# A change to a kernel

A Trainium2 kernel in Tile for eight cores. Each change is traced through the code before it is run; then its result is given, and at the end why.

## The inputs

From the reference program:

~~~python
D_MODEL = 1024
BATCH = 1
SEQ = 256
DEPTH = 2
CTX_LEN = 256
GRID_W = 64
EPS = 1e-6
NEG = -1e30
LB_FLOOR = 1e-30
ML_HEADS = 4
ML_HD = 96
ML_W = ML_HEADS * ML_HD
ML_CHUNK = 64
M_INIT = -1e30
HG_HEADS = 4
HG_DV = 64
HG_DK = 128
HG_W = HG_HEADS * HG_DV
HG_FW = HG_HEADS * HG_DK
HG_CHUNK = 32
DA_HEADS = 4
DA_HD = 48
DA_VD = 2 * DA_HD
DA_W = DA_HEADS * DA_VD
Q_BLOCK = 128
ROPE_BASE = 10000.0
D_MIX = ML_W + HG_W + DA_W
D_FF = ((8 * D_MODEL + 3 * 256 - 1) // (3 * 256)) * 256
IN_SIZES = (ML_W, ML_W, ML_W, ML_W, 2 * ML_HEADS, 2 * ML_HEADS,
            HG_FW, 2 * HG_FW, HG_W, HG_W,
            2 * DA_HEADS * DA_HD, 2 * DA_HEADS * DA_HD, DA_W)
D_IN = sum(IN_SIZES)
kernel_name = 'hybrid_mlstm_hgrn2_diffattn_dit_block'
_drawn_inputs = setup_float32
def setup_float32(seed: int = 0) -> dict:
    key = jax.random.key(0)
    ks = jax.random.split(key, 24)
    f32 = jnp.float32
    L = DEPTH
    D = D_MODEL
    def nrm(k, shape, s):
        return s * jax.random.normal(k, shape, f32)
    return {
        'x': nrm(ks[0], (BATCH, SEQ, D), 1.0),
        'c': nrm(ks[1], (BATCH, D), 1.0),
        'ctx': nrm(ks[2], (BATCH, CTX_LEN, D), 1.0),
        'c_ctx': nrm(ks[3], (D,), 1.0),
        'w_ada': nrm(ks[4], (L, D, 6 * D), 0.5 * D ** -0.5),
        'b_ada': nrm(ks[5], (L, 6 * D), 0.02),
        'g_pre_mix': 1.0 + nrm(ks[6], (L, D), 0.1),
        'g_post_mix': 1.0 + nrm(ks[7], (L, D), 0.1),
        'g_pre_ffn': 1.0 + nrm(ks[8], (L, D), 0.1),
        'g_post_ffn': 1.0 + nrm(ks[9], (L, D), 0.1),
        'w_in': nrm(ks[10], (L, D, D_IN), D ** -0.5),
        'b_in': nrm(ks[11], (L, D_IN), 0.02),
        'w_out': nrm(ks[12], (L, D_MIX, D), D_MIX ** -0.5),
        'ml_f_bias': jnp.linspace(3.0, 6.0, 2 * ML_HEADS, dtype=f32)[None] + nrm(ks[13], (L, 2 * ML_HEADS), 0.1),
        'ml_norm': 1.0 + nrm(ks[14], (L, ML_W), 0.1),
        'hg_lb': nrm(ks[15], (L, 2 * HG_FW), 1.0),
        'hg_norm': 1.0 + nrm(ks[16], (L, HG_W), 0.1),
        'da_lambda': nrm(ks[17], (L, 4, DA_HD), 0.1),
        'da_norm': 1.0 + nrm(ks[18], (L, DA_VD), 0.1),
        'w_ffn_gate': nrm(ks[19], (L, D, D_FF), D ** -0.5),
        'w_ffn_up': nrm(ks[20], (L, D, D_FF), D ** -0.5),
        'w_ffn_down': nrm(ks[21], (L, D_FF, D), D_FF ** -0.5),
    }
def setup_float32(seed=0):
    import zlib
    import numpy as np
    out = dict(_drawn_inputs(seed))
    spreads = {}
    factors = {}
    for name, (base, spread) in spreads.items():
        noise = np.random.default_rng([zlib.crc32(name.encode()), seed]).standard_normal(out[name].shape)
        drawn = base * np.exp(spread * noise) if base else spread * noise
        out[name] = jnp.asarray(drawn.astype(out[name].dtype))
    for name, factor in factors.items():
        out[name] = (out[name] * factor).astype(out[name].dtype)
    return out
def setup_inputs():
    return {k: jnp.asarray(v).astype(jnp.bfloat16) for k, v in setup_float32(0).items()}
~~~

## The kernel

This version passes the check below. Parts that the changes do not touch are left out, as marked.

~~~python
import math
import numpy as np
import ml_dtypes
import concourse.bass as bass
import concourse.tile as tile
from concourse import mybir
from concourse.kernels.custom_comms.mesh import (
    tile_mesh_allgather_device,
    tile_mesh_alltoall_device,
)
BF = mybir.dt.bfloat16
F32 = mybir.dt.float32
I8 = mybir.dt.int8
A = mybir.AluOpType
AF = mybir.ActivationFunctionType
AX = mybir.AxisListType
GROUPS = [list(range(8))]
EPS = 1e-6
NEG = -1e30
EXP_SET = "natural_log_exp_and_others"
SILU_SET = "silu_and_others"
CLAMP = -43.0
LN_S = -57.0 * math.log(2.0)
O_MQ, O_MK, O_MV, O_MO = 0, 384, 768, 1152
O_I, O_F = 1536, 1544
O_HQ, O_HF, O_HI, O_HG = 1552, 2064, 3088, 3344
O_DQ, O_DK, O_DV = 3600, 3984, 4368
LEVELS = (1, 2, 4, 8, 16, 32, 64)
C_MK, C_DK, C_MQ, C_DQ, C_HQ = 0, 96, 192, 288, 384
C_F, C_T, C_OG = 512, 768, 1028
N_WIN = 1188
T_MV, T_G, T_HI, T_DV = 0, 96, 100, 164
def input_shard_spec():
    full = ("core_a", "core_b", "hbm")
    return {
        "w_ada": (None, None, full),
        "b_ada": (None, full),
        "w_ffn_gate": (None, None, full),
        "w_ffn_up": (None, None, full),
        "w_ffn_down": (None, full, None),
    }
# ... lines 42 to 83 left out
def kernel(tc, ins, outs):
    nc = tc.nc
    V, S, G, PE, SP = nc.vector, nc.scalar, nc.gpsimd, nc.tensor, nc.sync
    out = outs[0]
    K = _consts()
# ... lines 89 to 96 left out
    with (
        tc.sbuf_pool(name="pers", bufs=1) as pers,
        tc.sbuf_pool(name="work", bufs=2) as work,
        tc.psum_pool(name="p_att", bufs=3) as p_att,
        tc.psum_pool(name="p_hg", bufs=2) as p_hg,
        tc.psum_pool(name="p_g", bufs=2) as p_g,
        tc.psum_pool(name="p_sm", bufs=1) as p_sm,
    ):
        cnt = [0]
        def T(shape, dt=F32, name=None):
            cnt[0] += 1
            nm = (name or "t") + str(cnt[0])
            return pers.tile(shape, dt, name=nm, tag=nm)
        def W(shape, dt, tag, bufs=None):
            cnt[0] += 1
            kw = {} if bufs is None else {"bufs": bufs}
            return work.tile(shape, dt, name=tag + str(cnt[0]), tag=tag, **kw)
        def PB(pool, shape, dt=F32):
            cnt[0] += 1
            return pool.tile(shape, dt, name="ps" + str(cnt[0]), tag=pool.name)
        turn = [0]
        def PS(shape, dt=F32):
            turn[0] += 1
            return PB((p_att, p_hg, p_g, p_att)[turn[0] % 4], shape, dt)
        def PT(shape, dt=BF):
            return PB(p_sm, shape, dt)
        S.preload_act_table_set(EXP_SET)
        wada = [pers.tile([128, 8, 768], BF, name="wada0", tag="ffn"), None]
# ... lines 125 to 132 left out
        R_ADA = 64
# ... lines 134 to 142 left out
        def warm(lhsT, n, rhs=None):
            ps = PS([128, 512])
            r = ident[:].unsqueeze(1).to_broadcast([128, 4, 128]) if rhs is None else rhs
            for _ in range(n):
                PE.matmul(ps[:, 0:r.free_size()], lhsT=lhsT, rhs=r, start=True, stop=True)
# ... lines 148 to 150 left out
        def win_seg(l, c, n, src):
            SP.dma_start(out=win[l][:, :, c:c + n], in_=ins["w_in"][l].rearrange("(k p) c -> p k c", p=128)[:, :, src])
        SEGS = dict(mv=(C_T + T_MV, 96, O_MV), hi=(C_T + T_HI, 64, O_HI), dv=(C_T + T_DV, 96, O_DV),
                    f0=(C_F, 128, O_HF), f1=(C_F + 128, 128, O_HF + 512), mk=(C_MK, 96, O_MK), mq=(C_MQ, 96, O_MQ), hq=(C_HQ, 128, O_HQ),
                    dk=(C_DK, 96, O_DK), dq=(C_DQ, 96, O_DQ), mo=(C_OG, 96, O_MO), hg=(C_OG + 96, 64, O_HG))
        def load_win(l, names, after=None):
            for nm in names:
                c, n, o = SEGS[nm]
                if after is not None:
                    G.tensor_copy(out=win[l][0:1, 0, c:c + 1], in_=after)
                win_seg(l, c, n, ds(sp_h * n + o, n))
        def load_wif(l):
            SP.dma_start(out=wif[:, l], in_=ins["w_in"][l].rearrange("(k p) c -> p k c", p=128)[:, :, O_I:O_I + 16])
        def win_gates(l):
            d = win[l]
            wv = wif[:, l].rearrange("p k (x q) -> p k x q", x=2)
            V.tensor_copy(out=d[:, :, C_T + T_G:C_T + T_G + 4:2], in_=wv[:, :, :, ds((1 - v_g) * 4 + v_h, 1)].rearrange("p k x q -> p k (x q)"))
            V.tensor_copy(out=d[:, :, C_T + T_G + 1:C_T + T_G + 4:2], in_=wv[:, :, :, ds(v_pid, 1)].rearrange("p k x q -> p k (x q)"))
        WIN_0 = ("mv", "hi")
        WIN_1 = ("dv", "f0", "f1", "mk", "mq", "hq", "dk", "dq", "mo", "hg")
        WIN_A = ("mv", "hi", "dv", "dk", "dq", "mk", "mq", "hq")
        WIN_B = ("mo", "hg", "f0", "f1")
        load_wif(0)
        load_win(0, WIN_0)
        BM, BD, BH, BV, BI, BFB, NB = 0, 384, 672, 1056, 1184, 1200, 1208
# ... lines 176 to 179 left out
        brow_all = pers.tile([1, 2, 4752], BF, name="brow_all", tag="wa")
# ... lines 181 to 183 left out
        def load_wout(l, after=None):
            w = ins["w_out"][l]
            wout.append(pers.tile([128, 4, 2, 1024], BF, name="wout%d" % l, tag="wout"))
# ... lines 187 to 195 left out
        def load_ffn(l, after=None):
            ffn = pers.tile([128, 2 * 8 * 352 + 3 * 1024], BF, name="ffn%d" % l, tag="ffn")
# ... lines 198 to 206 left out
            SP.dma_start(out=wd[l][0:96, 2, :], in_=ins["w_ffn_down"][l, 256:352])
        p_c = PT([128, 16])
        PE.transpose(p_c[:], crow[:], ident[0:16, 0:16])
        cv = T([128, 16], F32, "cv")
# ... lines 211 to 217 left out
        cols = T([128, 76], F32, "cols")
        p_rows = PT([128, 76])
        PE.transpose(p_rows[:], rows[0:76, :], ident[0:76, 0:76])
        V.tensor_copy(out=cols[:], in_=p_rows[:])
# ... lines 222 to 225 left out
        def ada(l, then=None):
            ps = PT([128, 6, 2], F32)
            for j in range(6):
                for k in range(8):
# ... lines 230 to 297 left out
                else:
                    S.activation(out=dst, in_=src, func=AF.Identity,
                                 scale=mod0["a1"][:, k, sec:sec + 1], bias=mod0["s1"][:, k, sec:sec + 1])
        ones_bf = T([128, 128], BF, "ones")
        V.memset(ones_bf[:], 1.0)
        ones_f = T([128, 128], F32, "onesf")
        G.memset(ones_f[:], 1.0)
        ident_f = T([128, 128], F32, "identf")
        G.tensor_copy(out=ident_f[:], in_=ident[:])
        neg_i = T([128, 128], BF, "negi")
        V.tensor_scalar(out=neg_i[:], in0=ident[:], scalar1=-1.0, scalar2=None, op0=A.mult)
        mm = T([128, 2, 128], F32, "mm")
        G.tensor_tensor(out=mm[:], in0=tri[:, 0:2, :], in1=ident_f[:].unsqueeze(1).to_broadcast([128, 2, 128]), op=A.add)
        G.tensor_scalar(out=mm[:], in0=mm[:], scalar1=-1.0, scalar2=-NEG, op0=A.add, op1=A.mult)
        for l in range(2):
            for c, o, x, n in ((BM, 0, 4, 96), (BH, O_HQ, 3, 128), (BV, O_HI, 2, 64), (BD, O_DQ, 3, 96)):
                src = brow_all[:, l, o:o + 4 * x * n].rearrange("a (x h n) -> a x h n", x=x, h=4)
                G.tensor_copy(out=brow[:, l, c:c + x * n].rearrange("a (x n) -> a x n", x=x),
                              in_=src[:, :, ds(g_h, 1), :].rearrange("a x h n -> a x (h n)"))
        G.tensor_copy(out=brow[:, :, BI:BI + 16], in_=brow_all[:, :, O_I:O_I + 16])
        trow = T([1, 2, 260], BF, "trow")
        frow = T([1, 2, 2], BF, "frow")
        orow = T([1, 2, 160], BF, "orow")
        G.tensor_copy(out=trow[:, :, T_MV:T_MV + 96], in_=brow[:, :, BM + 192:BM + 288])
        G.tensor_copy(out=trow[:, :, T_HI:T_HI + 64], in_=brow[:, :, BV:BV + 64])
        G.tensor_copy(out=trow[:, :, T_DV:T_DV + 96], in_=brow[:, :, BD + 192:BD + 288])
        G.tensor_copy(out=orow[:, :, 0:96], in_=brow[:, :, BM + 288:BM + 384])
        G.tensor_copy(out=orow[:, :, 96:160], in_=brow[:, :, BV + 64:BV + 128])
        bi = brow[:, :, BI:BI + 16].rearrange("a l (x q) -> a l x q", x=2)
        fb = brow[:, :, BFB:BFB + 8]
        for d, q in ((0, (1 - g_g) * 4 + g_h), (1, g_pid)):
            G.tensor_copy(out=trow[:, :, T_G + d:T_G + 4:2], in_=bi[:, :, :, ds(q, 1)].rearrange("a l x q -> a l (x q)"))
            G.tensor_copy(out=frow[:, :, d:d + 1], in_=fb[:, :, ds(q, 1)])
        p_b = PS([128, 2, 5])
        V.memset(p_b[:], 0.0)
        for l in range(2):
            for i, (o, n) in enumerate(((BM + 96, 96), (BD + 96, 96), (BM, 96), (BH, 128), (BD, 96))):
                PE.matmul(p_b[0:n, l, i:i + 1], lhsT=brow[:, l, o:o + n], rhs=ones_bf[0:1, 0:1], start=True, stop=True)
        bcols = T([128, 2, 5], F32, "bcols")
        V.tensor_copy(out=bcols[:], in_=p_b[:])
        wada[1] = pers.tile([128, 8, 768], BF, name="wada1", tag="wa")
        SP.dma_start(out=wada[1][:], in_=ins["w_ada"][1].rearrange("(k p) c -> p k c", p=128))
        load_wout(0)
        load_ffn(0)
        gain = T([128, 2, 256], F32, "gain")
        neglam = T([128, 2], F32, "neglam")
        lam_init = [0.8 - 0.6 * math.exp(-0.3 * l) for l in range(2)]
        def small_rows():
            for l in range(2):
                G.dma_start(out=lbrow[0:1, l], in_=ins["hg_lb"][l].rearrange("(d h p) -> h d p", d=2, h=4)[ds(g_h, 1)])
            G.dma_start(out=grow[0:1, :, 0:96], in_=ins["ml_norm"][:, ds(g_h * 96, 96)].unsqueeze(0))
            G.dma_start(out=grow[0:1, :, 96:160], in_=ins["hg_norm"][:, ds(g_h * 64, 64)].unsqueeze(0))
            G.dma_start(out=grow[0:1, :, 160:256], in_=ins["da_norm"][:, :].unsqueeze(0))
            G.dma_start(out=lrow[:], in_=ins["da_lambda"][:, :, :].unsqueeze(0))
            p_gn = PT([128, 512], F32)
            PE.matmul(p_gn[:], lhsT=ones_bf[0:1, :], rhs=grow[:].rearrange("a l c -> a (l c)"), start=True, stop=True)
            V.tensor_copy(out=gain[:].rearrange("p l c -> p (l c)"), in_=p_gn[:])
            lprod = W([1, 2, 2, 48], F32, "ta")
            lv = lrow[:].rearrange("a l (u w) d -> a l u w d", w=2)
            for l in range(2):
                V.tensor_tensor(out=lprod[:, l], in0=lv[:, l, :, 0, :], in1=lv[:, l, :, 1, :], op=A.mult)
            lsum = T([1, 4], F32, "lsum")
            V.reduce_sum(out=lsum[:], in_=lprod[:].rearrange("a l u d -> a (l u) d"), axis=AX.X)
            S.activation(out=lsum[:], in_=lsum[:], func=AF.Exp)
            lam_r = T([1, 2], F32, "lamr")
            V.tensor_tensor(out=lam_r[:], in0=lsum[:, 0:4:2], in1=lsum[:, 1:4:2], op=A.subtract)
            for l in range(2):
                V.tensor_scalar(out=lam_r[:, l:l + 1], in0=lam_r[:, l:l + 1], scalar1=lam_init[l], scalar2=None, op0=A.add)
            p_l = PT([128, 2], F32)
            PE.matmul(p_l[:], lhsT=ones_f[0:1, :], rhs=lam_r[:], start=True, stop=True)
            V.tensor_scalar(out=neglam[:], in0=p_l[:], scalar1=-1.0, scalar2=None, op0=A.mult)
            for l in range(2):
                V.tensor_scalar(out=gain[:, l, 160:256], in0=gain[:, l, 160:256], scalar1=1.0 - lam_init[l], scalar2=None, op0=A.mult)
        neg_row = T([1, 128], BF, "negrow")
        V.memset(neg_row[:], -1.0)
        def lower_bounds():
            p = PT([128, 256], F32)
            PE.matmul(p[:], lhsT=ones_bf[0:1, :], rhs=lbrow[:, 1].rearrange("a d c -> a (d c)"), start=True, stop=False)
            PE.matmul(p[:], lhsT=neg_row[:], rhs=lbrow[:, 0].rearrange("a d c -> a (d c)"), start=False, stop=True)
            o = T([128, 2, 256], F32, "lbo")
            e = W([128, 256], F32, "ta")
            d = W([128, 256], F32, "tb")
            V.tensor_copy(out=d[:], in_=p[:])
            S.activation(out=e[:], in_=d[:], func=AF.Abs)
            S.activation(out=e[:], in_=e[:], func=AF.Exp, scale=-1.0)
            S.activation(out=e[:], in_=e[:], func=AF.Ln, bias=1.0)
            V.scalar_tensor_tensor(out=o[:, 0], in0=d[:], scalar=0.0, in1=e[:], op0=A.min, op1=A.subtract)
            S.activation(out=o[:, 0], in_=o[:, 0], func=AF.Exp)
            V.tensor_scalar(out=o[:, 0], in0=o[:, 0], scalar1=1e-30, scalar2=None, op0=A.max)
            V.scalar_tensor_tensor(out=o[:, 1], in0=d[:], scalar=0.0, in1=e[:], op0=A.max, op1=A.add)
            V.tensor_scalar(out=o[:, 1], in0=o[:, 1], scalar1=-1.0, scalar2=LN_S, op0=A.mult, op1=A.add)
            v = o[:].rearrange("p x (d c) -> p x d c", d=2)
            return v[:, 0], v[:, 1]
        ysends = [T([128, 8, 2, 32], BF, "ysend"), T([128, 8, 2, 32], BF, "ysend")]
        for t in ysends:
            G.memset(t[:], 0.0)
        lbs = {}
        def rstd_cols(dst, src, n):
            S.activation(out=dst, in_=src, func=AF.Ln, scale=1.0 / n, bias=eps_t[:])
            S.activation(out=dst, in_=dst, func=AF.Exp, scale=-0.5)
        xres = T([128, 8, 2, 32], F32, "xres")
        ENG = {mybir.EngineType.PE, mybir.EngineType.DVE, mybir.EngineType.Activation}
        def bsum(sq):
            pss = PB(p_sm, [128, 32])
            for k in range(8):
                PE.matmul(pss[:], lhsT=ones_bf[:], rhs=sq[:, k, :], start=(k == 0), stop=(k == 7))
            return pss
        def bsum_rstd(pss):
            r = W([128, 32], F32, "rstdw", 3)
            S.activation(out=r[:], in_=pss[:], func=AF.Ln, scale=1.0 / 1024, bias=eps_t[:])
            S.activation(out=r[:], in_=r[:], func=AF.Exp, scale=-0.5)
            return r[:].unsqueeze(1).to_broadcast([128, 8, 32])
        def sec(m, i):
            return m[:, :, i].unsqueeze(2).to_broadcast([128, 8, 32])
        def chain(z, gg, a, s, i, dst, n_warm=0):
            pz = PB(p_g, [128, 8, 32])
            z(pz)
            yield
            sq = W([128, 8, 32], BF, "sq", 2)
            S.activation(out=sq[:], in_=pz[:], func=AF.Square)
            zg = W([128, 8, 32], F32, "zg2", 2)
            V.tensor_tensor(out=zg[:], in0=pz[:], in1=sec(gg, i), op=A.mult)
            pss = bsum(sq)
            yield
            r = bsum_rstd(pss)
            V.tensor_tensor(out=zg[:], in0=zg[:], in1=r, op=A.mult)
            V.tensor_tensor(out=xres[:, :, i, :], in0=xres[:, :, i, :], in1=zg[:], op=A.add)
            if a is None:
                return
            yield
            sq = W([128, 8, 32], BF, "sq", 2)
            S.activation(out=sq[:], in_=xres[:, :, i, :], func=AF.Square)
            xg = W([128, 8, 32], F32, "zg2", 2)
            V.tensor_tensor(out=xg[:], in0=xres[:, :, i, :], in1=sec(a, i), op=A.mult)
            pss = bsum(sq)
            if n_warm:
                warm(ident[:], 6, flat3(sq[:]))
            yield
            r = bsum_rstd(pss)
            V.tensor_tensor(out=xg[:], in0=xg[:], in1=r, op=A.mult)
            h = W([128, 8, 32], BF, "h2")
            V.tensor_tensor(out=h[:], in0=xg[:], in1=sec(s, i), op=A.add)
            if n_warm:
                warm(ident[:], max(0, n_warm - 6), flat3(h[:]))
            tile_mesh_allgather_device(tc, flat4(dst[:]), flat3(h[:]), "R p f -> S p R f", replica_groups=GROUPS)
            yield
        def run(*gens):
            for g in gens:
                for _ in g:
                    pass
        flat3 = lambda ap: ap.rearrange("p k t -> p (k t)")
        flat4 = lambda ap: ap.rearrange("p r k t -> p r (k t)")
        halls = {}
        def out_proj(l, i, ymix):
            m = mods[l]
            def z(pz):
                for j in range(8):
                    for x in range(8):
                        PE.matmul(pz[:, j, :], lhsT=wout[l][:, x // 2, x % 2, j * 128:j * 128 + 128], rhs=ymix[:, x // 2, x % 2, :],
                                  start=(x == 0), stop=(x == 7))
            halls[i] = W([128, 8, 8, 32], BF, ("q0", "q3")[i], 1)
            return chain(z, m["gg1"], m["a2"], m["s2"], i, halls[i], 14 if l == 1 else 6 * (1 - i))
        def ffn_steps(l, i):
# ... lines 461 to 466 left out
            def gate_up(f):
                fw = 128 if f < 2 else 96
                pgus[f] = PB(p_att, [128, 2, 256])
                for x, wt in enumerate((wg[l], wu[l])):
                    for k in range(8):
                        PE.matmul(pgus[f][0:fw, x, :], lhsT=wt[:, k, f * 128:f * 128 + fw], rhs=hall[:, :, k, :], start=(k == 0), stop=(k == 7))
# ... lines 473 to 484 left out
            def silu_post(f):
                fw = 128 if f < 2 else 96
                if l == 0:
                    V.tensor_tensor(out=sgs[f], in0=sgs[f], in1=pgus[f][0:fw, 0, :], op=A.mult)
                V.tensor_tensor(out=act[0:fw, f, :], in0=sgs[f], in1=pgus[f][0:fw, 1, :], op=A.mult)
            zs = W([128, 8, 8, 32], BF, ("q1", "q4")[i], 1)
            pds = []
            def down(jj, q, fs):
                j = 2 * jj + q
                for f in fs:
                    fw = 128 if f < 2 else 96
                    PE.matmul(pds[jj][:, q, :], lhsT=wd[l][0:fw, f, j * 128:j * 128 + 128], rhs=act[0:fw, f, :], start=(f == 0), stop=(f == 2))
            def down_start():
                pds.extend(PB(p, [128, 2, 256]) for p in (p_hg, p_hg, p_g, p_att))
                for jj in range(4):
                    down(jj, 0, (0, 1))
# ... lines 501 to 508 left out
            def send():
                zr = zrs[i] = W([128, 8, 8, 32], BF, ("q2", "q5")[i], 1)
                if l == 1:
                    tc.keep_in_program_order(S.preload_act_table_set(EXP_SET))
                    warm(ident[:], 12, zs[:, :, 7, :])
                tile_mesh_alltoall_device(tc, flat4(zr[:]), flat4(zs[:]), replica_groups=GROUPS)
            return gate_up, silu_pre, silu_post, down_start, down_end, send, zs
        def ffn(l, i):
            gu, pre, post, start, end, send, _ = ffn_steps(l, i)
            gu(0), pre(0), gu(1), pre(1), post(0), gu(2), pre(2), post(1), post(2)
            start()
            for jj in range(4):
                end(jj)
            send()
        zrs = {}
        def ffn_out(l, i):
            def z(pz):
                for r in range(8):
                    PE.matmul(flat3(pz[:]), lhsT=ident[:], rhs=flat3(zrs[i][:, r]), start=(r == 0), stop=(r == 7))
            if l == 1:
                return chain(z, mods[l]["gg2"], None, None, i, None)
            halls[i] = W([128, 8, 8, 32], BF, ("q0", "q3")[i], 1)
            return chain(z, mods[l]["gg2"], mods[1]["a1"], mods[1]["s1"], i, halls[i])
        def next_input(i):
            src = halls[i][:].rearrange("p r k c -> p k r c")
            dst = hT0[:].rearrange("p k a (r c) -> p k a r c", c=32)
            for tile, g in ((1 + i, v_g), (3 * i, 1 - v_g)) if i == 1 else ((3 * i, 1 - v_g), (1 + i, v_g)):
                for kh in range(2):
                    kk = slice(4 * kh, 4 * kh + 4)
                    V.tensor_copy(out=dst[:, kk, tile], in_=src[:, kk, ds(g * 4, 4), :])
        def mixers(l, hT, after_projections=None):
# ... lines 540 to 544 left out
            def proj(pool, c, n, mov, nt):
                ps = PB(pool, [128, 512])
                for k in range(8):
                    PE.matmul(ps[0:n, 0:nt], lhsT=w[:, k, c:c + n], rhs=mov(k), start=(k == 0), stop=(k == 7))
                return ps
# ... lines 550 to 564 left out
            def rope_raw(ps, bias, n):
                raw = W([96, 512], BF, "draw")
                S.activation(out=raw[:, 0:n], in_=ps[0:96, 0:n], func=AF.Identity, bias=bias)
                return raw
            def roped(raw, n, m, r0, dst):
                pr = PB(p_hg, [128, 256])
                PE.matmul(pr[0:96, 0:m], lhsT=perm[:], rhs=raw[:, 0:m], start=True, stop=True)
                ta = W([96, 256], F32, "ta")
# ... lines 573 to 578 left out
            def p_t(a):
                ps = PB(p_att, [128, 260])
                for k in range(8):
                    PE.matmul(ps[:], lhsT=hT[:, k, a, :], rhs=w[:, k, C_T:C_T + 260], start=(k == 0), stop=False)
                PE.matmul(ps[:, T_G + 2:T_G + 4], lhsT=ones_bf[0:1, :], rhs=frow[:, l, :], start=False, stop=False)
                PE.matmul(ps[:], lhsT=ones_bf[0:1, :], rhs=trow[:, l, :], start=False, stop=True)
                V.tensor_copy(out=gsel[:, a, :], in_=ps[:, T_G:T_G + 4])
                S.activation(out=tm[:, a, :], in_=ps[:], func=AF.Copy)
            lfh = W([128, 2, 2, 4], BF, "lfh", 1)
            def log_forget():
                fx = gsel[:, :, 2:4]
                lf = W([128, 2, 4], F32, "lf", 1)
                t1 = W([128, 4, 2], F32, "gt1", 1)
                V.scalar_tensor_tensor(out=t1[:], in0=fx, scalar=-1.0, in1=fx, op0=A.mult, op1=A.max)
                S.activation(out=t1[:], in_=t1[:], func=AF.Exp, scale=-1.0)
                S.activation(out=t1[:], in_=t1[:], func=AF.Ln, bias=1.0)
                V.scalar_tensor_tensor(out=lf[:].rearrange("p d a -> p a d"), in0=fx, scalar=0.0, in1=t1[:], op0=A.min, op1=A.subtract)
                V.tensor_copy(out=lfh[:, 0], in_=lf[:])
                V.tensor_tensor(out=lfh[:, 1], in0=lf[:], in1=lfh[:, 0], op=A.subtract)
            def p_f(b):
                ps = PB(p_hg, [128, 2, 256])
                for q in range(2):
                    a = 2 * b + q
                    for k in range(8):
                        PE.matmul(ps[:, q, :], lhsT=hT[:, k, a, :], rhs=w[:, k, C_F:C_F + 256], start=(k == 0), stop=False)
                    PE.matmul(ps[:, q, :], lhsT=ones_bf[0:1, :], rhs=brow[:, l, BH + 128:BH + 384], start=False, stop=True)
                V.tensor_scalar(out=u[:, 2 * b:2 * b + 2].rearrange("p a d c -> p (a d c)"), in0=ps[:].rearrange("p a c -> p (a c)"),
                                scalar1=-80.0, scalar2=None, op0=A.max)
            bown = W([128, 2, 2], F32, "bown", 1)
            dgs = []
            def cum_forget():
                pb = PB(p_sm, [128, 2, 4])
                for x in range(2):
                    la = lfh[:, x, 0, :]
                    mmf(pb[:, 0, :], tri[:, 2, :], la, x == 0, False)
                    mmf(pb[:, 0, 2:3], ones_bf[:], la[:, 3:4], False, False)
                    mmf(pb[:, 0, 0:2], ones_bf[:], la[:, 3:4].to_broadcast([128, 2]), False, False)
                    mmf(pb[:, 0, 0:2], ones_bf[:], la[:, 2:3].to_broadcast([128, 2]), False, False)
                    mmf(pb[:, 0, 1:2], ones_bf[:], la[:, 0:1], False, x == 1)
                for x in range(2):
                    lb_ = lfh[:, x, 1, :]
                    mmf(pb[:, 1, :], tri[:, 3, :], lb_, x == 0, False)
                    mmf(pb[:, 1, 3:4], ones_bf[:], lb_[:, 2:3], False, False)
                    mmf(pb[:, 1, 1:2], ones_bf[:], lb_[:, 2:3], False, False)
                    mmf(pb[:, 1, 1:2], ones_bf[:], lb_[:, 3:4], False, x == 1)
                gg = W([128, 2, 4], F32, "gg", 1)
                V.tensor_tensor(out=gg[:], in0=gsel[:, :, 0:2].rearrange("p a d -> p d a"), in1=pb[:], op=A.subtract)
                V.tensor_copy(out=bown[:, :, 0:ns], in_=pb[:, :, 1:1 + ns])
                for d in range(2):
                    dg = W([128, 4, 128], F32, "pm")
                    V.tensor_tensor(out=dg[:], in0=ident_f[:].unsqueeze(1).to_broadcast([128, 4, 128]),
                                    in1=gg[:, d, :].unsqueeze(2).to_broadcast([128, 4, 128]), op=A.mult)
                    dgs.append(dg)
                    yield
            def p_g2():
                for d in range(2):
                    pg = PB(p_g, [128, 512])
                    PE.matmul(pg[:], lhsT=ones_f[:], rhs=flat(dgs[d][:]), start=True, stop=True)
                    Gm.append(pg)
            half = lambda q: (lambda k: flat(hT[:, k, 2 * q:2 * q + 2, :]))
            raws = {}
            def p_mk(q):
                ps = proj(p_att, C_MK, 96, half(q), 256)
                S.activation(out=mk[:, 256 * q:256 * q + 256], in_=ps[0:96, 0:256], func=AF.Identity, bias=bcol(0))
            def p_mq():
                ps = proj(p_att, C_MQ, 96, mov_own, on)
                V.tensor_scalar(out=flat(mq[:, 0:ns]), in0=ps[0:96, 0:on], scalar1=bcol(2), scalar2=96.0 ** -0.5, op0=A.add, op1=A.mult)
            def p_dk(q):
                ps = proj(p_att, C_DK, 96, half(q), 256)
                if q == 0:
                    raws["k"] = rope_raw(ps, bcol(1), 256)
                else:
                    S.activation(out=dk[:, 256:512], in_=ps[0:96, 0:256], func=AF.Identity, bias=bcol(1))
            def p_hq():
                ps = proj(p_att, C_HQ, 128, mov_own, on)
                S.activation(out=hq, in_=ps[:, 0:on], func=AF.Identity, bias=bcol(3, 128))
            def p_dq():
                ps = proj(p_att, C_DQ, 96, mov_own, on)
                raws["q"] = rope_raw(ps, bcol(4), on)
            def rope_k():
                roped(raws["k"], 256, 256, 0, dk)
            def rope_q():
                roped(raws["q"], on, 128, 128, dq)
            def p_og():
                pog = PB(p_att, [128, 2, 160])
                for i in range(ns):
                    for k in range(8):
                        PE.matmul(pog[:, i, :], lhsT=hT[:, k, 1 + i, :], rhs=w[:, k, C_OG:C_OG + 160], start=(k == 0), stop=False)
                    PE.matmul(pog[:, i, :], lhsT=ones_bf[0:1, :], rhs=orow[:, l, :], start=False, stop=True)
                V.tensor_scalar(out=og[:, 0:ns], in0=pog[:, 0:ns], scalar1=CLAMP, scalar2=None, op0=A.max)
                S.activation(out=gt[:, 0:ns, 96:160], in_=pog[:, 0:ns, 96:160], func=AF.Copy)
            hq = W([128, 256], F32, "hq", 1)[:, 0:on]
            gt_ = {}
            def gates(x):
                if not gt_:
                    gt_["La"], gt_["Lp"] = W([128, 4, 2, 128], F32, "q2", 1), W([128, 4, 2, 128], F32, "q3", 1)
                    LKS = W([128, 2, 2, 4, 2, 128], BF, "zs", 1)
                    gt_["LK"] = LKS[:, 0]
                    gt_["LS"] = LKS[:, 1].rearrange("p x a d c -> p (x a d c)").rearrange("p (d x a c) -> p d x a c", d=2, x=2, a=4)
                sl = slice(2 * x, 2 * x + 2)
                two = lambda t: t[:, sl].rearrange("p a d c -> p (a d c)")
                La, Lp, LK, LS = gt_["La"], gt_["Lp"], gt_["LK"], gt_["LS"]
                S.activation(out=two(E_), in_=two(u), func=AF.Exp, scale=-1.0)
                S.activation(out=two(Lp), in_=two(E_), func=AF.Ln, scale=2.0 ** -57, bias=lns_t[:])
                yield
                if l == 0:
                    V.tensor_scalar(out=two(La), in0=two(E_), scalar1=1e-30, scalar2=None, op0=A.mult)
                    V.scalar_tensor_tensor(out=two(LK[:, 1]), in0=two(u), scalar=-LN_S, in1=two(Lp), op0=A.add, op1=A.add)
                    S.activation(out=two(La), in_=two(La), func=AF.Ln, scale=2.0 ** -57, bias=lns_t[:])
                else:
                    lb, ln1m = lbs["lb"], lbs["ln1m"]
                    V.tensor_tensor(out=La[:, sl], in0=E_[:, sl], in1=lb.unsqueeze(1).to_broadcast([128, 2, 2, 128]), op=A.mult)
                    G.tensor_tensor(out=u[:, sl], in0=u[:, sl], in1=ln1m.unsqueeze(1).to_broadcast([128, 2, 2, 128]), op=A.subtract)
                    S.activation(out=two(La), in_=two(La), func=AF.Ln, scale=2.0 ** -57, bias=lns_t[:])
                    V.tensor_tensor(out=two(LK[:, 1]), in0=two(u), in1=two(Lp), op=A.add)
                yield
                V.tensor_tensor(out=two(LK[:, 0]), in0=two(La), in1=two(Lp), op=A.subtract)
                for d, g in ((0, 1 - v_g), (1, v_g)):
                    V.tensor_copy(out=LS[:, d, :, sl, :], in_=LK[:, :, sl, ds(g, 1), :].rearrange("p x a d c -> p x a (d c)"))
            Xes = {}
            def levels(i):
                a = 1 + i
                LK, LA = gt_["LK"], gt_["LS"][:, 0, 0]
                Xe = Xes[i] = W([128, 16, 128], BF, "Xe")
                for qk in (1, 0):
                    X = [PB(p_hg, [128, 4, 128]) for _ in range(2)]
                    for d in range(2):
                        e = d if qk == 1 else 1 - d
                        for li, b in enumerate(LEVELS):
                            o = X[li // 4][:, li % 4, :].rearrange("p (n e b) -> p n e b", e=2, b=b)[:, :, e, :]
                            has_l = not (qk == 1 and b == 1)
                            if has_l:
                                mmf(o, LK[:, 0, a, d, :], lev[:, d, qk, li, :].rearrange("p (n b) -> p n b", b=b), True, qk == 0)
                            if qk == 1:
                                ni = neg_i[:].rearrange("p (n e b) -> p n e b", e=2, b=b)[:, :, e, :]
                                mmf(o, LK[:, 1, a, d, :], ni, not has_l, True)
                    if qk == 1:
                        mmf(X[1][:, 3, :], LK[:, 1, a, 0, :], neg_i[:], True, True)
                    else:
                        mmf(X[1][:, 3, :], LA[:, a, :], tri[:, 2, :], True, True)
                    for t in range(2):
                        o = 8 * (1 - qk) + 4 * t
                        S.activation(out=Xe[:, o:o + 4], in_=X[t][:], func=AF.Exp)
                    yield
            def half_queries():
                for j in range(2):
                    V.tensor_scalar(out=dqj[:, j, 0:on], in0=dq[:, 0:on], scalar1=hmask[:, j:j + 1], scalar2=None, op0=A.mult)
            def queries():
                hqe = W([128, 256], F32, "ta")[:, 0:on]
                V.tensor_scalar(out=hqe, in0=hq, scalar1=CLAMP, scalar2=None, op0=A.max)
                S.activation(out=hqe, in_=hqe, func=AF.Exp, scale=-1.0)
                S.activation(out=hqe, in_=hqe, func=AF.Ln, bias=1.0)
                S.activation(out=hqe, in_=hqe, func=AF.Exp, scale=-1.0)
                V.tensor_tensor(out=flat(qs[:, 0:ns]), in0=hq, in1=hqe, op=A.mult)
            if l == 0:
                with tc.manual_schedule(engines={mybir.EngineType.PE}):
                    p_t(0), p_t(1), p_t(2), p_t(3), log_forget()
                    p_f(0), p_f(1), run(cum_forget(), gates(0))
                    p_mk(0), p_mk(1), p_g2(), run(gates(1)), p_mq(), p_dk(0), p_dk(1), p_hq(), rope_k(), p_dq(), p_og(), rope_q()
                half_queries()
                queries()
            if l == 0:
                after_projections()
            ocat = W([128, 2, 256], F32, "ocat", 1)
            ss = W([128, 2, 3], F32, "ss", 1)
            PARTS = ((0, 96), (96, 160), (160, 256))
            def out_part(i, x, po):
                lo, hi = PARTS[x]
                jk = W([128, 96], BF, "jk")
                S.activation(out=jk[:, 0:hi - lo], in_=po, func=AF.Square, scale=(hi - lo) ** -0.5, accum_out=ss[:, i, x:x + 1])
                V.tensor_copy(out=ocat[:, i, lo:hi], in_=po)
            def weighted_av(i, x, terms, v0, dv):
                pt = PB(p_att, [128, 4, 128])
                lo = min(t[1] for t in terms)
                for j in range(lo, 4):
                    use = [t for t in terms if t[1] <= j <= t[2]]
                    for n_, (av, _, _, dgm) in enumerate(use):
                        PE.matmul(pt[:, j, :], lhsT=av[:, j * 128:j * 128 + 128], rhs=dgm[:], start=(n_ == 0), stop=(n_ == len(use) - 1))
                aT = W([128, 4, 128], BF, "aT", 3)
                S.activation(out=aT[:, lo:4], in_=pt[:, lo:4], func=AF.Copy)
                yield
                po = PT([128, dv], F32)
                for j in range(lo, 4):
                    PE.matmul(po[:], lhsT=aT[:, j, :], rhs=tm[:, j, v0:v0 + dv], start=(j == lo), stop=(j == 3))
                out_part(i, x, po[:])
            Mx = W([128, 2, 2], F32, "Mx", 1)
            nMx = W([128, 2, 2], F32, "nMx", 1)
            emt = W([128, 2, 2], F32, "emt", 1)
            den = W([128, 2, 2], F32, "den", 1)
            tmpx = W([128, 2], F32, "tmpx", 1)
            dmc = {}
            def row_max():
                if ns == 2:
                    for d in range(2):
                        dmc[d] = W([128, 128], F32, "dmc", 2)
                        V.tensor_tensor_reduce(out=dmc[d][:], in0=Gm[d][:, 256:384], in1=mm[:, d, :], scale=1.0, scalar=-3e38,
                                               op0=A.add, op1=A.max, accum_out=Mx[:, d, 1:2])
                    V.reduce_max(out=tmpx[:, 0:1], in_=Gm[0][:, 384:512], axis=AX.X)
                    V.tensor_tensor(out=Mx[:, 0, 1:2], in0=Mx[:, 0, 1:2], in1=tmpx[:, 0:1], op=A.max)
                for d in range(2):
                    V.tensor_tensor(out=Gm[d][:, 128:256], in0=Gm[d][:, 128:256], in1=mm[:, d, :], op=A.add)
                    V.reduce_max(out=Mx[:, d, 0:1], in_=Gm[d][:, 128 * d:512], axis=AX.X)
                V.tensor_scalar(out=nMx[:, :, 0:ns], in0=Mx[:, :, 0:ns], scalar1=-1.0, scalar2=None, op0=A.mult)
                V.tensor_tensor(out=emt[:, :, 0:ns], in0=nMx[:, :, 0:ns], in1=bown[:, :, 0:ns], op=A.subtract)
                S.activation(out=emt[:, :, 0:ns], in_=emt[:, :, 0:ns], func=AF.Exp)
# ... lines 784 to 786 left out
            def states():
                LK, LS = gt_["LK"], gt_["LS"]
                KA, KB = PB(p_hg, [128, 4, 128]), PB(p_hg, [128, 2, 128])
                LA, NA, LB, NB_ = LS[:, 0, 0], LS[:, 0, 1], LS[:, 1, 0], LS[:, 1, 1]
                mmf(KA[:, 0, :], tri[:, 0, :], LA[:, 0, :], True, False)
                mmf(KA[:, 0, :], neg_i[:], NA[:, 0, :], False, True)
                mmf(KA[:, 1:3, :], tri[:, 0, :], LA[:, 2:4, :], True, False)
                mmf(KA[:, 1:3, :], neg_i[:], NA[:, 2:4, :], False, False)
                mmf(KA[:, 1:3, :], ones_bf[:], LA[:, 0:1, :].to_broadcast([128, 2, 128]), False, False)
                mmf(KA[:, 2, :], ones_bf[:], LA[:, 2, :], False, True)
                na = 3
                if ns == 2:
                    na = 4
                    mmf(KA[:, 3, :], tri[:, 0, :], LA[:, 3, :], True, False)
                    mmf(KA[:, 3, :], neg_i[:], NA[:, 3, :], False, True)
                mmf(KB[:], tri[:, 1, :], LB[:, 2:4, :], True, False)
                mmf(KB[:], neg_i[:], NB_[:, 2:4, :], False, False)
                mmf(KB[:, 0, :], ones_bf[:], LB[:, 3, :], False, True)
                kst = W([128, 6, 128], BF, "kst", 1)
                S.activation(out=kst[:, 0:na], in_=KA[:, 0:na], func=AF.Exp)
                S.activation(out=kst[:, 4:6], in_=KB[:], func=AF.Exp)
                yield
                pst = PB(p_hg, [128, 3, 64])
                for n_, (j, a) in enumerate(((0, 0), (1, 2), (2, 3))):
                    mmf(pst[:, 0, :], kst[:, j, :], vv(a), n_ == 0, n_ == 2)
                for n_, (j, a) in enumerate(((4, 2), (5, 3))):
                    mmf(pst[:, 1, :], kst[:, j, :], vv(a), n_ == 0, n_ == 1)
                if ns == 2:
                    mmf(pst[:, 2, :], kst[:, 3, :], vv(3), True, True)
                V.tensor_copy(out=st[:, 0:ns + 1], in_=pst[:, 0:ns + 1])
                pR = PB(p_hg, [128, 3, 128])
                for i in range(ns):
                    mmf(pR[:, i, :], LK[:, 1, 1 + i, 1, :], neg_i[:], True, True)
                mmf(pR[:, 2, :], LB[:, 1, :], tri[:, 3, :], True, True)
                if ns == 1:
                    S.activation(out=xR[:, 0], in_=pR[:, 0], func=AF.Exp)
                    S.activation(out=xR[:, 2], in_=pR[:, 2], func=AF.Exp)
                else:
                    S.activation(out=xR[:], in_=pR[:], func=AF.Exp)
                V.tensor_tensor(out=xR[:, 2], in0=xR[:, 2], in1=qs[:, 0], op=A.mult)
            def mlstm_out(i):
                pS = PB(p_att, [128, 512])
                k0 = 256 * i
                PE.matmul(pS[:, k0:512], lhsT=mq[:, i, :], rhs=mk[:, k0:512], start=True, stop=True)
                terms = []
                for d in range(2):
                    dd = W([128, 512], BF, "dd", 3)
                    if i == 0:
                        lo, hi = 128 * d, 512
                        S.activation(out=dd[:, lo:hi], in_=Gm[d][:, lo:hi], func=AF.Exp, bias=nMx[:, d, i:i + 1])
                    else:
                        lo, hi = 256, 512 - 128 * d
                        S.activation(out=dd[:, 256:384], in_=dmc[d][:], func=AF.Exp, bias=nMx[:, d, i:i + 1])
                        if d == 0:
                            S.activation(out=dd[:, 384:512], in_=Gm[d][:, 384:512], func=AF.Exp, bias=nMx[:, d, i:i + 1])
                    av = W([128, 512], BF, "av", 4)
                    V.tensor_tensor_reduce(out=av[:, lo:hi], in0=pS[:, lo:hi], in1=dd[:, lo:hi], scale=1.0, scalar=0.0,
                                           op0=A.mult, op1=A.add, accum_out=den[:, d, i:i + 1])
                    dgm = W([128, 128], BF, "dgm", 4)
                    terms.append((av, lo // 128, hi // 128 - 1, dgm))
                V.tensor_tensor(out=emt[:, :, i], in0=den[:, :, i], in1=emt[:, :, i], op=A.max)
                V.scalar_tensor_tensor(out=den[:, :, i], in0=den[:, :, i], scalar=-1.0, in1=emt[:, :, i], op0=A.mult, op1=A.max)
                V.reciprocal(out=den[:, :, i], in_=den[:, :, i])
                for d in range(2):
                    V.tensor_scalar(out=terms[d][3][:], in0=ident[:], scalar1=den[:, d, i:i + 1], scalar2=None, op0=A.mult)
                yield
                yield from weighted_av(i, 0, terms, T_MV, 96)
            def diff_out(i):
                k0 = 256 * i
                mx = W([128, 2], F32, "dmx")
                zs = W([128, 2], F32, "dzs")
                rz = W([128, 2], F32, "drz")
                terms = []
                for j in range(2):
                    pS = PB(p_att, [128, 512])
                    PE.matmul(pS[:, k0:512], lhsT=dqj[:, j, i * 128:i * 128 + 128], rhs=dk[:, k0:512], start=True, stop=True)
                    V.reduce_max(out=mx[:, j:j + 1], in_=pS[:, k0:512], axis=AX.X, negate=True)
                    e = W([128, 512], BF, "de", 4)
                    S.activation(out=e[:, k0:512], in_=pS[:, k0:512], func=AF.Exp, bias=mx[:, j:j + 1], accum_out=zs[:, j:j + 1])
                    dgm = W([128, 128], BF, "dgm", 4)
                    terms.append((e, k0 // 128, 3, dgm))
                yield
                V.reciprocal(out=rz[:], in_=zs[:])
                V.tensor_scalar(out=terms[0][3][:], in0=ident[:], scalar1=rz[:, 0:1], scalar2=None, op0=A.mult)
                V.tensor_scalar(out=terms[1][3][:], in0=ident[:], scalar1=rz[:, 1:2], scalar2=neglam[:, l:l + 1], op0=A.mult, op1=A.mult)
                yield from weighted_av(i, 2, terms, T_DV, 96)
            def hgrn_out(i):
                a, Xe = 1 + i, Xes[i]
                V.tensor_tensor(out=Xe[:, 8:16], in0=Xe[:, 8:16], in1=qs[:, i].unsqueeze(1).to_broadcast([128, 8, 128]), op=A.mult)
                pm = W([128, 8, 128], BF, "pm")
                for hf in range(2):
                    P = PB(p_hg, [128, 4, 128])
                    for t in range(4):
                        li = 4 * hf + t
                        if li < 7:
                            mmf(P[:, t, :], Xe[:, li, :], Xe[:, 8 + li, :], True, True)
                        else:
                            mmf(P[:, t, :], Xe[:, 7, :], qs[:, i], True, False)
                            mmf(P[:, t, :], xR[:, i], qs[:, i], False, True)
                    V.tensor_tensor(out=pm[:, 4 * hf:4 * hf + 4], in0=P[:], in1=masks[:, 4 * hf:4 * hf + 4], op=A.mult)
                yield
                po = PT([128, 64], F32)
                for li in range(8):
                    mmf(po[:], pm[:, li, :], vv(a), li == 0, False)
                if i == 0:
                    mmf(po[:], Xe[:, 15, :], st[:, 0, :], False, False)
                    mmf(po[:], xR[:, 2], st[:, 1, :], False, True)
                else:
                    mmf(po[:], Xe[:, 15, :], st[:, 2, :], False, True)
                out_part(i, 1, po[:])
            rs = W([128, 2, 3], F32, "rs", 1)
            yb = W([128, 2, 256], BF, "yb", 1)
            def finish(i):
                rstd_cols(rs[:, i], ss[:, i], 1.0)
                for x, (lo, hi) in enumerate(PARTS):
                    gsrc = og[:, i, lo:hi] if x < 2 else gain[:, l, lo:hi]
                    V.scalar_tensor_tensor(out=yb[:, i, lo:hi], in0=ocat[:, i, lo:hi], scalar=rs[:, i, x:x + 1], in1=gsrc, op0=A.mult, op1=A.mult)
                pt = PB(p_att, [128, 2, 128], BF)
                for f in range(2):
                    PE.transpose(pt[:, f, :], yb[:, i, f * 128:f * 128 + 128], ident[:])
                ysend = ysends[(l + i) % 2]
                V.tensor_copy(out=ysend[:, ds(v_g * 4, 4), :, :].rearrange("p r f t -> p f r t"),
                              in_=pt[:].rearrange("p f (r t) -> p f r t", t=32))
                yrecv = W([128, 8, 2, 32], BF, "yrecv")
                if l == 1:
                    warm(ident[:], 3, ysend[:].rearrange("p r f t -> p (r f t)"))
                tile_mesh_alltoall_device(tc, yrecv[:].rearrange("p r f t -> p r (f t)"), ysend[:].rearrange("p r f t -> p r (f t)"),
                                          replica_groups=GROUPS)
                ymix = W([128, 4, 2, 32], BF, "ymix")
                G.tensor_copy(out=ymix[:].rearrange("p r f t -> p r (f t)"), in_=yrecv[:, ds(g_g * 4, 4)].rearrange("p r f t -> p r (f t)"))
                if l == 0 and i == 0:
                    load_win(1, WIN_A, yrecv[0:1, 0, 0, 0:1])
                return ymix
            def out_gates():
                E2 = V if l == 0 else G
                o_ = og[:, 0:ns]
                S.activation(out=o_, in_=o_, func=AF.Exp, scale=-1.0)
                S.activation(out=o_, in_=o_, func=AF.Ln, bias=1.0)
                S.activation(out=o_, in_=o_, func=AF.Exp, scale=-1.0)
                E2.tensor_tensor(out=o_, in0=o_, in1=gain[:, l, 0:160].unsqueeze(1).to_broadcast([128, ns, 160]), op=A.mult)
                E2.tensor_tensor(out=og[:, 0:ns, 96:160], in0=og[:, 0:ns, 96:160], in1=gt[:, 0:ns, 96:160], op=A.mult)
            if l == 1:
                with tc.manual_schedule(engines=ENG):
                    lbs["lb"], lbs["ln1m"] = lower_bounds()
                    p_t(0), p_t(1), next_input(1), p_f(0), run(gates(0)), p_t(2), p_t(3), log_forget(), p_f(1)
                    after_projections()
                    gate1, cum, lev1, sta = gates(1), cum_forget(), levels(0), states()
                    ml, diff, hgrn = mlstm_out(0), diff_out(0), hgrn_out(0)
                    next(gate1), next(cum), next(gate1), run(cum, gate1)
                    p_hq(), p_og(), p_mq(), next(lev1), p_mk(0), p_g2()
                    out_gates(), queries(), run(lev1), row_max()
                    p_mk(1), next(sta), p_dk(0), p_dq(), next(ml)
                    rope_k(), rope_q(), half_queries(), run(sta), p_dk(1)
                    next(diff), next(hgrn), next(ml), next(diff), run(hgrn, ml, diff)
                    y_lat = finish(0)
                return run(out_proj(1, 0, y_lat))
            row_max()
            run(states())
            out_gates()
            run(mlstm_out(0), levels(0), hgrn_out(0), diff_out(0))
            y_lat = finish(0)
            run(mlstm_out(1), levels(1), hgrn_out(1))
            lat = out_proj(0, 0, y_lat)
            with tc.manual_schedule(engines=ENG):
                diff = diff_out(1)
                next(diff), next(lat), next(diff), next(lat), next(lat)
                run(diff)
                y_ctx = finish(1)
                run(lat)
                return y_ctx
        ENG = {mybir.EngineType.PE, mybir.EngineType.DVE, mybir.EngineType.Activation}
        mods = [mod0, None]
        def prepare_next():
            p_x = PT([128, 8, 64])
            for k in range(8):
                PE.transpose(p_x[:, k, :], xown[:, k * 128:(k + 1) * 128], ident[0:64, 0:64])
            V.tensor_copy(out=xres[:].rearrange("p k s i -> p (k s i)"), in_=p_x[:].rearrange("p k t -> p (k t)"))
            small_rows()
            mods[1] = ada(1)
            win[1] = pers.tile([128, 8, N_WIN], BF, name="win1", tag="wa")
            win_gates(1)
        def next_weights():
            load_wout(1, hT0[0:1, 0, 2, 0:1])
            load_ffn(1, hT0[0:1, 0, 2, 0:1])
        y_ctx = mixers(0, hT0, prepare_next)
        with tc.manual_schedule(engines=ENG):
            ctx = out_proj(0, 1, y_ctx)
            gu, pre, post, start, end, send, _ = ffn_steps(0, 0)
            next(ctx), next(ctx)
            gu(0), next(ctx), next(ctx), gu(1), next(ctx)
            load_win(1, WIN_B, halls[0][0:1, 0, 0, 0:1])
            pre(0), gu(2), pre(1), post(0)
            gu_c, pre_c, post_c, start_c, end_c, send_c, zr_c = ffn_steps(0, 1)
            pre(2), post(1), gu_c(0), post(2), start(), pre_c(0)
            end(0), end(1), end(2), end(3), send()
            lat = ffn_out(0, 0)
            gu_c(1), post_c(0), pre_c(1), gu_c(2), post_c(1), pre_c(2), next(lat), next(lat)
            post_c(2), start_c(), next(lat), end_c(0), end_c(1), next(lat), end_c(2), end_c(3), send_c(), next(lat)
            warm(ident[:], 12, zr_c[:, :, 7, :])
            ctx = ffn_out(0, 1)
            next(ctx), next(ctx)
            warm(ident[:], 8, zr_c[:, :, 7, :])
            next(ctx), next(ctx)
            next_input(0)
            next(ctx)
        mixers(1, hT0, next_weights)
        ffn(1, 0)
        run(ffn_out(1, 0))
        xb = W([128, 8, 32], BF, "ta")
        V.tensor_copy(out=xb[:], in_=xres[:, :, 0, :])
        po = PT([128, 2, 128])
        for q in range(4):
            for j in range(2):
                PE.transpose(po[32 * q:32 * q + 32, j, :], xb[:, 2 * q + j, :], ident[:])
        xo = W([128, 256], BF, "tb")
        V.tensor_copy(out=xo[:], in_=po[:].rearrange("p j c -> p (j c)"))
        xall = W([128, 8, 256], BF, "q0", 1)
        tile_mesh_allgather_device(tc, xall[:], xo[:], "R p f -> S p R f", replica_groups=GROUPS)
        ov = out[0].rearrange("(r i) (q f) -> q i r f", i=32, q=4)
        for q in range(4):
            (SP if q % 2 == 0 else S).dma_start(out=ov[q], in_=xall[32 * q:32 * q + 32])
~~~

## The check

Each version is built for the chip and then run in the instruction-level simulator with its race detector on. The run must end, and the outputs must be finite and agree with the reference within bounds. A version can fail by a data race, a semaphore race, a deadlock, NaN or inf, wrong values, a read of memory that it has not written, or a refusal by the build. The simulator fills memory that was never written with NaN and refuses most reads of bytes that still belong to an earlier tile. Tile gives a tile its slot at its first write; tiles of one tag take their slots in the order in which the code first writes them, while other ready work may be reordered; a deadlock over slots is found when the kernel is built.

## Change 1, to the kernel above

~~~diff
--- before.py
+++ after.py
@@ -371,7 +371,7 @@
         neg_row = T([1, 128], BF, "negrow")
         V.memset(neg_row[:], -1.0)
         def lower_bounds():
-            p = PT([128, 256], F32)
+            p = PB(p_att, [128, 256])
             PE.matmul(p[:], lhsT=ones_bf[0:1, :], rhs=lbrow[:, 1].rearrange("a d c -> a (d c)"), start=True, stop=False)
             PE.matmul(p[:], lhsT=neg_row[:], rhs=lbrow[:, 0].rearrange("a d c -> a (d c)"), start=False, stop=True)
             o = T([128, 2, 256], F32, "lbo")
@@ -690,8 +690,9 @@
                     V.tensor_tensor(out=La[:, sl], in0=E_[:, sl], in1=lb.unsqueeze(1).to_broadcast([128, 2, 2, 128]), op=A.mult)
                     G.tensor_tensor(out=u[:, sl], in0=u[:, sl], in1=ln1m.unsqueeze(1).to_broadcast([128, 2, 2, 128]), op=A.subtract)
                     S.activation(out=two(La), in_=two(La), func=AF.Ln, scale=2.0 ** -57, bias=lns_t[:])
+                yield
+                if l == 1:
                     V.tensor_tensor(out=two(LK[:, 1]), in0=two(u), in1=two(Lp), op=A.add)
-                yield
                 V.tensor_tensor(out=two(LK[:, 0]), in0=two(La), in1=two(Lp), op=A.subtract)
                 for d, g in ((0, 1 - v_g), (1, v_g)):
                     V.tensor_copy(out=LS[:, d, :, sl, :], in_=LK[:, :, sl, ds(g, 1), :].rearrange("p x a d c -> p x a (d c)"))
@@ -927,17 +928,17 @@
                 E2.tensor_tensor(out=og[:, 0:ns, 96:160], in0=og[:, 0:ns, 96:160], in1=gt[:, 0:ns, 96:160], op=A.mult)
             if l == 1:
                 with tc.manual_schedule(engines=ENG):
-                    lbs["lb"], lbs["ln1m"] = lower_bounds()
                     p_t(0), p_t(1), next_input(1), p_f(0), run(gates(0)), p_t(2), p_t(3), log_forget(), p_f(1)
                     after_projections()
                     gate1, cum, lev1, sta = gates(1), cum_forget(), levels(0), states()
                     ml, diff, hgrn = mlstm_out(0), diff_out(0), hgrn_out(0)
-                    next(gate1), next(cum), next(gate1), run(cum, gate1)
-                    p_hq(), p_og(), p_mq(), next(lev1), p_mk(0), p_g2()
-                    out_gates(), queries(), run(lev1), row_max()
-                    p_mk(1), next(sta), p_dk(0), p_dq(), next(ml)
-                    rope_k(), rope_q(), half_queries(), run(sta), p_dk(1)
-                    next(diff), next(hgrn), next(ml), next(diff), run(hgrn, ml, diff)
+                    next(gate1), next(cum), next(gate1)
+                    p_hq(), p_og(), p_mq(), run(cum, gate1)
+                    p_dk(0), p_dq(), rope_k(), rope_q(), half_queries()
+                    next(lev1), p_mk(0), p_g2(), p_mk(1)
+                    queries(), out_gates(), run(lev1), row_max()
+                    p_dk(1), next(sta), next(diff), next(ml), run(sta)
+                    next(hgrn), next(diff), next(ml), run(hgrn, ml, diff)
                     y_lat = finish(0)
                 return run(out_proj(1, 0, y_lat))
             row_max()
@@ -981,7 +982,9 @@
             end(0), end(1), end(2), end(3), send()
             lat = ffn_out(0, 0)
             gu_c(1), post_c(0), pre_c(1), gu_c(2), post_c(1), pre_c(2), next(lat), next(lat)
-            post_c(2), start_c(), next(lat), end_c(0), end_c(1), next(lat), end_c(2), end_c(3), send_c(), next(lat)
+            post_c(2), start_c(), next(lat), end_c(0), end_c(1), next(lat), end_c(2), end_c(3), send_c()
+            lbs["lb"], lbs["ln1m"] = lower_bounds()
+            next(lat)
             warm(ident[:], 12, zr_c[:, :, 7, :])
             ctx = ffn_out(0, 1)
             next(ctx), next(ctx)
~~~

### Trace

**1. Diff inventory.**
- Hunk 1: `p = PB(p_att, [128, 256])` replaces `PT`. The PSUM tile of `lower_bounds` moves from tag `p_sm` (1 slot) to `p_att` (3 slots).
- Hunk 2: in `gates`, the layer 1 write of `LK[:, 1]` moves behind the second `yield`.
- Hunk 3: layer 1 no longer calls `lower_bounds`, and its steps are reordered. Touched, among others: `pm`, `draw`, `ta`, `dgm`, `aT`, `p_att`, `p_hg`, `p_g`, `p_sm`.
- Hunk 4: `lower_bounds()` is called after `send_c()` and before the fifth `next(lat)`.

**2. Hunk 1, legality.** The tile is 256 fp32 values, or 1024 bytes, so it fits a 2 KiB bank. The two matmuls carry `start=True, stop=False` and then `start=False, stop=True`. The Trainium skill's PSUM page says the first clears the has_written bits over the bank and the second adds where they are set. Is another accumulation open in that bank? The tile owns its `p_att` slot, so no other group lies there. The only PSUM reader is `V.tensor_copy(out=d[:], in_=p[:])`, with a single PSUM input, which VectorE may read.

**3. Hunk 4, inputs under their names.** `lower_bounds` reads `lbrow`, `neg_row` and `ones_bf`.
- `lbrow` is filled by `G.dma_start(out=lbrow[0:1, l], ...)` in `small_rows`, for l = 0 and 1. That runs from `prepare_next`, passed as `after_projections` to `mixers(0, ...)`, which is traced before this block.
- `neg_row` and `ones_bf` are memset earlier still.
- The allocation line of `lbrow` is left out. The only printed writers are those DMAs, so the earlier read gets the same bytes.
- The results go to `lbs`, a dictionary of the enclosing scope. The one reader is `lb, ln1m = lbs["lb"], lbs["ln1m"]` under layer 1, in a later `mixers(1, ...)`. The `lbo` tile has its own persistent tag and is not overwritten.

**4. Hunk 4, slots.** What does `lat` hold at this point? By `chain`, next 1 ends after `z`, next 2 after the first `bsum`, next 3 after the `xres` update, and next 4 after the second `bsum`. Two nexts stand on the `gu_c(1)` line and two between `start_c` and `send_c`. So at the new call the second `pss` is still unread in the only `p_sm` slot, and its reader `bsum_rstd` comes with next 5, after `lower_bounds`. A `PT` tile here would wait on a read queued behind it. The new tile takes `p_att`, so that cycle does not arise.

Is a `p_att` slot free? Its latest tiles are `pgus[0..2]` of the context half and `pds[3]`. `post_c(0..2)` reads the first three, and all the `end_c` steps precede the call. `down_end` is left out; the printed call order places the end of every `pds` tile before it. The next `p_att` writer therefore waits only on reads issued earlier.

`e` (`ta`) and `d` (`tb`) have two slots each. No generator suspended here holds either tag: `lat` holds only `xg` (`zg2`), `sq` and `pss`.

**5. Hunk 4, engine order and tables.** PE writes `p`, V copies `d`, S runs Abs, Exp and Ln, V forms `o[:, 0]`, S takes its Exp, then V finishes. Each wait points backward in the program, so fixed order on PE, DVE and ACT cannot close a loop. Functions Abs, Exp and Ln: does the layer 0 FFN leave the silu set active? The skill's ScalarE page warns that a function missing from the active set gives garbage silently, but adds that a back-end pass places a load before every activation that needs one. `silu_pre` is left out; `if l == 0:` in `silu_post` multiplies a sigmoid by the gate, and the set reload in `send` is for `l == 1` only, consistent with layer 0 staying on exp.

**6. Hunk 2.** For layer 0 the second `yield` stays where it was and the new `if l == 1` is skipped, so the sequence is unchanged. For layer 1, `two(LK[:, 1])` is now computed after resumption. Could anything read `LK[:, 1]` before? In trip x = 0, `run(gates(0))` exhausts the generator. In trip x = 1, two nexts reach the second yield and `run(cum, gate1)` finishes it. `levels` and `states`, the readers outside `gates`, start after that line. The add reads `u`, changed by `G.tensor_tensor(out=u[:, sl], ...)`; Tile tracks this write before read across engines. `Lp` is not rewritten in between.

**7. Hunk 3, generator counts.** `cum` has two yields: one next, then run. `gate1` has two: two nexts, then run. `lev1` has two: one next, then run. `sta` and `hgrn` have one each. `ml` and `diff` have two each (their own and that of `weighted_av`) and receive two nexts. No next meets an exhausted generator.

**8. Hunk 3, data order.**
- `dgs`: `next(cum)` makes `dgs[0]`, `run(cum, gate1)` makes `dgs[1]`, then `p_g2` reads both. The `pm` tag has two slots; the next user is `hgrn_out`, after `p_g2`.
- `raws["k"]` and `raws["q"]` fill the two `draw` slots, and `rope_k`, `rope_q` follow at once.
- `half_queries` reads `dq` after `rope_q` writes it. `dk[:, 256:512]` comes from `p_dk(1)`, before `next(diff)`; its other half comes from `rope_k`.
- `row_max` needs `Gm` and `bown`: both are earlier. `next(ml)` needs `mq`, both halves of `mk` and `nMx`: all earlier.
- `run(sta)` multiplies `xR[:, 2]` by `qs`, after `queries`, which follows `p_hq`. `out_gates` follows `p_og`. `hgrn` follows `run(lev1)` and `run(sta)`.

Every read has its producer above it.

**9. Hunk 3, slots.** `p_hg` (2): each `p_f` tile, each `roped` tile, each `X` pair, `KA`/`KB`, then `pst` and `pR` are consumed before the generator yields or the call ends, and the two `P` tiles come last and are also read before their yield. `p_att` (3): `diff` uses two `pS`, `ml` one, both read before yielding; each `pt` is read into `aT` before yielding. `p_g` (2): the two `Gm` tiles are held until `mlstm_out` reads them, and no `p_g` user falls between. `p_sm`: `pb` is read into `gg` and `bown` before the first yield of `cum`; each `po` is read by `out_part` at once.

`dgm` (4): `diff` creates its pair first but `next(diff)` writes it at the second trip, then `ml` has its own first writes; four tiles in four slots. `aT` has two tiles for three slots, `av` two for four, `de` two for four. `ta` is used by `roped`, then `queries`, each finished within its call.

**10. Weighing.** No fault was found. The riskiest new access is the PSUM tile of `lower_bounds` beside a suspended `lat` chain; `p = PB(p_att, [128, 256])` closes it. Remaining doubt lies in unprinted `down_end`, `silu_pre` and `roped`. The forecast is that the version passes.

Verdict before the run: it passes the check (chance of passing: 90 in 100).

### Result

The version passed the check.

## Why change 1 passed

A near version deadlocked:

~~~text
concourse.bass_interp.DeadlockException: Deadlock detected!
Tile ps280_1716 (needed by I-1717, InstMatmult from kernel.py::375) is waiting for a slot of tag 'p_sm' of pool 'p_sm' (bufs=1); all of that tag's slots are held by ps278_1690.
If the tiles on a line above must be live at the same time, raise bufs= for their tag or give some of them another tag.
Core 0, ins I-1718, InstMatmult from kernel.py::376 deadlocked waiting for instruction I-1717, InstMatmult from kernel.py::375 to start in instruction I-1718
Core 0, ins I-1722, InstTensorCopy from kernel.py::380 deadlocked waiting for instruction I-1718, InstMatmult from kernel.py::376 to complete in instruction I-1722
[cut]
~~~

From that version to this one:

~~~diff
--- before.py
+++ after.py
@@ -372,5 +372,5 @@
         V.memset(neg_row[:], -1.0)
         def lower_bounds():
-            p = PT([128, 256], F32)
+            p = PB(p_att, [128, 256])
             PE.matmul(p[:], lhsT=ones_bf[0:1, :], rhs=lbrow[:, 1].rearrange("a d c -> a (d c)"), start=True, stop=False)
             PE.matmul(p[:], lhsT=neg_row[:], rhs=lbrow[:, 0].rearrange("a d c -> a (d c)"), start=False, stop=True)
~~~

The easiest place to break is the new `lower_bounds()` call between `send_c()` and the fifth `next(lat)`. By then `lat` has had four nexts, so its second `bsum` has written `pss` into the only `p_sm` slot. Its reader is the `Ln` in `bsum_rstd(pss)`, traced only in the fifth next. Under `tc.manual_schedule(engines=ENG)`, ACT runs the activations of `lower_bounds` first; these need `d`, copied from `p`.

`p = PB(p_att, [128, 256])` keeps this legal, because the first matmul does not need the slot of `pss`. The printed calls place the `post_c` reads of the `pgus` tiles before it.

With `p = PT([128, 256], F32)` the build stopped. `ps280_1716`, needed by matmul I-1717, waited for `p_sm`, held by `ps278_1690`. I-1718 waited for I-1717, and tensor copy I-1722 for I-1718. The count fits if the left-out `down_end` takes no number: `ps278` is `pss`, `send_c` takes one number for its receive tile, and `p` is `ps280`. The closing link through ACT lies in the cut part, so it is read from the code.

The rule, from the code and the message: with `bufs=1`, a tile cannot be first written in fixed order ahead of the last read of the tile holding the slot when that read is queued behind work that needs the new tile. The kernel before change 1 also used `PT` in `lower_bounds`, but called it at the start of layer 1, when both chains had finished.

On a chip. No chip run of this version is shown, and a pass in the simulator leaves that open.

The trace in hindsight. The forecast was right. Step 4 decided it: four nexts, an unread `pss` in the single `p_sm` slot, and a `p_att` tile that avoids the cycle. The near run confirms that a `PT` tile would have waited.

One claim in step 9 is false: "then `ml` has its own first writes". `mlstm_out` writes its two `dgm` tiles before its first yield, so `next(ml)` writes them before the second `next(diff)` writes the pair of `diff`. There are still four tiles in four slots.

The doubts about `down_end`, `silu_pre` and `roped` rested on left-out lines; the pass settles them for the simulator only. The table argument in step 5 relied partly on inferring what `silu_pre` computes.

To carry over. When a helper is moved into a fixed-order span between the nexts of a generator, list the PSUM tiles the suspended generator has written but not yet had read. Then check that the helper's tile takes no single-slot tag among them.
